# A change to a kernel

A Trainium2 kernel in raw Bass. Each change is traced through the code before it is run; then its result is given, and at the end why.

## The inputs

From the reference program:

~~~python
D_MODEL = 1024
BATCH = 1
SEQ = 512
DEPTH = 1
N_HEADS = 8
QK_NOPE_DIM = 64
QK_ROPE_DIM = 32
V_HEAD_DIM = 64
Q_LORA_RANK = 256
KV_LORA_RANK = 128
ATTN_WIDTH = N_HEADS * V_HEAD_DIM
CONV_WIDTH = 512
CONV_K = 3
N_BRANCH = 2
BRANCH_WIDTH = 512
D_FF = 2816
N_SUB = 3
ROPE_THETA = 10000.0
Q_BLOCK = 128
EPS = 1e-6
IN_COLS = Q_LORA_RANK + KV_LORA_RANK + QK_ROPE_DIM + 3 * CONV_WIDTH + N_BRANCH * D_MODEL
GRID_W = 64
CTX_LEN = 256
D_FOURIER = 256
FOURIER_GROUPS = 4
D_CONV = 256
CONV_WIDTH_2 = 31
N_NA_HEADS = 8
NA_HEAD_DIM = 64
D_NA = N_NA_HEADS * NA_HEAD_DIM
WIN_ROWS = 8
WIN_COLS = 16
QKV_START = D_FOURIER + 2 * D_CONV
KV_START = QKV_START + D_NA
D_IN = QKV_START + 3 * D_NA
D_MIX = D_FOURIER + D_CONV + D_NA
D_FF_2 = 4 * D_MODEL
N_MOD = 6
RMS_EPS = 1e-6
LN_EPS = 1e-5
_drawn_inputs = setup_inputs
def setup_inputs(seed=0):
    out = dict(first_inputs(seed))
    for name, value in second_inputs(seed + 1).items():
        if name != "x":
            out[name + "_2"] = value
    return out
def setup_inputs(seed=0):
    import zlib
    import numpy as np
    out = dict(_drawn_inputs(seed))
    spreads = {}
    factors = {'b_ada': 2.979,
     'q_a_norm': 8.0,
     'kv_a_norm': 8.0,
     'q_norm_nope': 8.0,
     'k_norm_nope': 8.0,
     'q_norm_rope': 8.0,
     'k_norm_rope': 8.0,
     'norm1_g_2': 4.511,
     'conv_dw_b_2': 30.781,
     'conv_norm_g_2': 20.909,
     'conv_norm_b_2': 49.707,
     'conv_pw_b_2': 44.007,
     'na_rpb_2': 8.0,
     'norm2_g_2': 3.664}
    for name, (base, spread) in spreads.items():
        noise = np.random.default_rng([zlib.crc32(name.encode()), seed]).standard_normal(out[name].shape)
        drawn = base * np.exp(spread * noise) if base else spread * noise
        out[name] = __import__('jax').numpy.asarray(drawn.astype(out[name].dtype))
    for name, factor in factors.items():
        out[name] = (out[name] * factor).astype(out[name].dtype)
    return out
~~~

## The kernel

This version passes the check below. Parts that the changes do not touch are left out, as marked.

~~~python
import numpy as np
import concourse.bass as bass
from concourse import mybir
from contextlib import ExitStack, contextmanager
F32 = mybir.dt.float32
F32R = mybir.dt.float32r
I32 = mybir.dt.int32
ALU = mybir.AluOpType
ACT = mybir.ActivationFunctionType
AX = mybir.AxisListType
P = 128
D = 1024
KC = D // P
S = 512
TT = S // P
CTX = 256
FF = 2816
EPS, LN_EPS = 1e-6, 1e-5
H = 8
DN, DR, DV = 64, 32, 64
DQ = DN + DR
QR, KR = 256, 128
CW, CK = 512, 3
COLS, ROWS = 64, 8
WIN = 16
QC = 16
KW = 32
NEAR = (0, QC // 2, QC // 2 + WIN, 2 * WIN)
VARIANT = (0, 1, 1, 2)
RPB_R, RPB_C = 2 * ROWS - 1, 2 * WIN - 1
SPAN = (ROWS - 1) * RPB_C + KW + WIN
BIAS_BANKS = (2, 3, 5)
SPAN_IN = SPAN - SPAN % 16
CW2, CK2 = 256, 31
PAD2 = CK2 // 2
DH = 64
NEG = -1e30
ROUND = 1.5 * 2.0 ** 23
HALF_TURN = float(np.float32(np.pi)) - 2.0 ** -22
TURN = (6.28125, 0.0019354820251464844, -1.7484555314695172e-07)
RING = 4
LEAD = 3
STRIP = KC * P
GEM = 256
GEM_RING = 4
FOLD = GEM // 32
FFN_PARTS = [(0, 8), (8, 8), (16, 6)]
FFN_STRIPS = sum(2 * n + KC for _, n in FFN_PARTS)
U_FFN0 = 0
U_LATENT = U_FFN0 + FFN_STRIPS
U_CONV = U_LATENT + 4
U_GATE = U_CONV + 12
U_BRANCH = U_GATE + 16
U_OUT = U_BRANCH + KC
U_FFN1 = U_OUT + KC
U_CTX = U_FFN1 + FFN_STRIPS
U_IN2 = U_CTX + 8
U_OUT2 = U_IN2 + 18
U_MLP = U_OUT2 + KC
MLP_PARTS = 4
STRIPS = U_MLP + MLP_PARTS * 2 * KC
V_NORM, V_N1G, V_N2G, V_FIN = 0, 24, 32, 40
V_QA, V_KVA, V_DWB, V_LNG, V_LNB, V_PWB, V_CONV, V_ROWS = 48, 50, 51, 53, 55, 57, 59, 71
# ... lines 64 to 66 left out
class Tally:
    def __init__(self, sem):
        self.sem, self.n, self.it, self.per, self.start = sem, 0, None, 0, 0
    def enter(self, it, per):
        self.it, self.per, self.start = it, per, self.n
    def leave(self, times):
        assert self.n == self.start + self.per, (self.sem, self.n, self.start, self.per)
        self.n, self.it = self.start + self.per * times, None
    def add(self, k=1):
        self.n += k
        return self.n if self.it is None else self.it * self.per + self.n
@contextmanager
def loop(eng, times, *tallies):
    if times == 1:
        yield 0
        return
    with eng.Fori(0, times) as it:
        for t, per in tallies:
            t.enter(it, per)
        yield it
        for t, per in tallies:
            t.leave(times)
def block_pair_kernel(nc, a, out):
    with ExitStack() as ctx:
        place = [(nc.sbuf_base + 63) // 64 * 64]
        def sb(name, shape, dt=F32, over=None):
            size = int(np.prod(shape[1:])) * 4
            offset = place[0] if over is None else over
            if over is None:
                place[0] += (size + 63) // 64 * 64
            t = nc.alloc_sbuf_tensor_at(name, shape, dt, offset=offset)
            where[name] = offset
            return t
        where = {}
        X = sb("X", [P, KC * S])
        H_HI = sb("H_HI", [P, KC * S], F32R)
        H_LO = sb("H_LO", [P, KC * S], F32R)
        place[0] += 64
        A_HI = sb("A_HI", [P, KC * S], F32R)
        A_LO = sb("A_LO", [P, KC * S], F32R)
        RAW = sb("RAW", [P, RING * STRIP])
        W_HI = sb("W_HI", [P, RING * STRIP], F32R)
        W_LO = sb("W_LO", [P, RING * STRIP], F32R)
        COL1 = sb("COL1", [P, V_ROWS + 1])
        CRAW = sb("CRAW", [P, 3 * KC])
        COL2 = sb("COL2", [P, M_CTX])
        COL3 = sb("COL3", [P, 2 * CK2])
        CSIL = sb("CSIL", [P, 3 * KC])
        IDENT = sb("IDENT", [P, P])
        ONES = sb("ONES", [P, P])
        FLIP = sb("FLIP", [P, P])
        SUM32 = sb("SUM32", [P, 32])
        MOD = sb("MOD", [P, M_COLS])
        AMOD = sb("AMOD", [P, A_COLS])
        GHALF = sb("GHALF", [P, 3 * KC])
        CONST = sb("CONST", [P, 4])
        STAT = sb("STAT", [P, 256])
        FOLDED = sb("FOLDED", [P, M_COLS * 4])
        SQ = sb("SQ", [P, 2 * S])
        UN = sb("UN", [P, 2 * S])
        NRM = sb("NRM", [P, 4 * S], over=where["SQ"])
        RINV = sb("RINV", [P, S])
        DIAG = sb("DIAG", [P, S], over=where["RINV"])
        RMS = sb("RMS", [P, 2 * TT])
        SG = sb("SG", [P, 2 * S], over=where["SQ"])
        HF = sb("HF", [P, 2 * S], over=where["UN"])
        SSUM = sb("SSUM", [P, S])
        scratch = place[0]
        assert scratch + 60 * 1024 <= nc.sbuf_usable_end, (scratch, nc.sbuf_usable_end)
        GBUF = sb("GBUF", [P, GEM_RING * KC * GEM], over=scratch)
        GACC = sb("GACC", [P, 2 * GEM], over=scratch + GEM_RING * KC * GEM * 4)
        PBUF = sb("PBUF", [P, 3 * KC * GEM], over=scratch + 35 * 1024)
        GTURN = sb("GTURN", [P, GEM], over=where["GACC"] + 2 * GEM * 4)
        GATES = sb("GATES", [P, 2 * KC * S], over=scratch)
        XV = sb("XV", [P, 4 * S], over=scratch)
        UPAD = S + CK - 1
        UB = sb("UB", [P, 4 * UPAD], over=scratch + 4 * S * 4)
        QTOK = sb("QTOK", [P, TT * H * DQ], over=scratch + 2 * KC * S * 4)
        KTOK = sb("KTOK", [P, TT * H * DQ], over=where["QTOK"] + TT * H * DQ * 4)
        KRF = sb("KRF", [DR, S], over=where["QTOK"])
        V = sb("V", [P, TT * H * DV], over=where["QTOK"])
        small = [where["KTOK"] + TT * H * DQ * 4]
        def small_sb(name, shape, dt=F32):
            t = sb(name, shape, dt, over=small[0])
            small[0] += (int(np.prod(shape[1:])) * 4 + 31) // 32 * 32
            assert small[0] <= nc.sbuf_usable_end
            return t
        POS = small_sb("POS", [P, TT], I32)
        FREQ = small_sb("FREQ", [P, DR // 2])
        HEADW = small_sb("HEADW", [P, 2 * DN + 2 * DR])
        KRT = small_sb("KRT", [P, TT * DR])
        CAUSAL = small_sb("CAUSAL", [P, P])
        ANGLE = small_sb("ANGLE", [P, 3 * TT * DR // 2])
        COS = small_sb("COS", [P, TT * DR // 2])
        SIN = small_sb("SIN", [P, TT * DR // 2])
        UQ = sb("UQ", [P, 2 * H * DQ], over=where["A_HI"])
        CKVT = sb("CKVT", [P, S], over=where["A_HI"] + 2 * H * DQ * 4)
        UKV = sb("UKV", [P, H * (DN + DV)], over=where["A_LO"])
        CQT = sb("CQT", [P, 2 * S], over=where["A_LO"] + H * (DN + DV) * 4)
        QT = sb("QT", [DQ, H * S], over=where["H_HI"])
        KT = sb("KT", [DQ, H * S], over=where["H_LO"])
        PROB = sb("PROB", [P, 4 * S], over=where["V"] + TT * H * DV * 4)
        PT = sb("PT", [P, 3 * S], over=where["PROB"] + 4 * S * 4)
        assert where["PT"] + 3 * S * 4 <= where["KTOK"] + TT * H * DQ * 4
        TQ0 = sb("TQ0", [P, H * DQ], over=where["SQ"])
        TQ1 = sb("TQ1", [P, H * DQ], over=where["UN"])
        CTOK = sb("CTOK", [P, 2 * D], over=scratch + 51 * 1024)
        C_HI = sb("C_HI", [P, KC * CTX], F32R, over=scratch + 35 * 1024)
        C_LO = sb("C_LO", [P, KC * CTX], F32R, over=scratch + 43 * 1024)
        KEYS = S + CTX
        KT2 = sb("KT2", [P, 4 * KEYS], over=scratch)
        QZ = sb("QZ", [P, 8 * S], over=scratch + 12 * 1024)
        VT = sb("VT", [P, 2 * TT * ROWS * KW], over=scratch + 28 * 1024)
        VW = sb("VW", [P, 8 * H * DH], over=scratch + 36 * 1024)
        VTC = sb("VTC", [P, 4 * CTX], over=scratch + 52 * 1024)
        VC = sb("VC", [P, 2 * H * DH], over=scratch + 56 * 1024)
        MASK = sb("MASK", [P, 3 * KW], over=scratch + 60 * 1024)
        assert scratch + 60 * 1024 + 3 * KW * 4 <= nc.sbuf_usable_end
        TCOS = sb("TCOS", [P, TT * S], over=where["A_HI"])
        TSIN = sb("TSIN", [P, TT * S], over=where["A_LO"])
        UT = sb("UT", [P, 2 * S], over=where["A_HI"] + 4 * S * 4)
        FT = sb("FT", [P, 2 * S], over=where["A_HI"] + 4 * S * 4)
        ACC = sb("ACC", [P, 2 * S], over=where["A_HI"] + 6 * S * 4)
        CPAD = S + CK2 - 1
        CV = sb("CV", [P, 2 * CPAD], over=where["A_LO"] + 4 * S * 4)
        DFEAT = sb("DFEAT", [P, 2 * P], over=where["CV"] + 2 * CPAD * 4 // 64 * 64 + 64)
        WF = sb("WF", [P, 2 * 2 * P], over=where["DFEAT"] + 2 * P * 4)
        assert where["WF"] + 4 * P * 4 <= where["A_LO"] + KC * S * 4
        PW = sb("PW", [P, 2 * CW2], over=where["RINV"])
        BIAS = sb("BIAS", [P, 3 * H * ROWS * KW], over=where["H_HI"])
        RPB = sb("RPB", [P, H * SPAN_IN + 16], over=where["H_LO"] + 4 * S * 4)
        assert where["RPB"] + H * SPAN_IN * 4 + 64 == where["A_HI"]
        CSQ = sb("CSQ", [P, 2 * S], over=where["CV"])
        UC = sb("UC", [P, TT * S], over=where["SQ"])
        PT2 = sb("PT2", [P, 3 * S], over=where["RPB"])
        PROB2 = sb("PROB2", [P, 4 * S], over=where["SQ"])
        XTOK = sb("XTOK", [P, TT * D], over=where["A_HI"])
        ROWS1 = sb("ROWS1", [V_ROWS, P], over=where["A_LO"])
        ROWS2 = sb("ROWS2", [M_CTX, P], over=where["A_LO"] + 512)
        ROWS3 = sb("ROWS3", [2 * CK2, P], over=where["A_LO"] + 1024)
        GROW = sb("GROW", [1, 3 * GEM], over=where["A_LO"] + 2048)
        YT = sb("YT", [P, KC * S], over=where["H_HI"])
        YTOK = sb("YTOK", [P, TT * D], over=where["A_HI"])
        bank = [ctx.enter_context(nc.psum_tensor(f"bank{i}", [P, S], F32)) for i in range(8)]
        def sem(name):
            return ctx.enter_context(nc.semaphore(name))
        raw_in = [sem(f"raw_in{i}") for i in range(RING)]
# ... lines 214 to 303 left out
        ft_act = sem("ft_act")
        ft_dve = sem("ft_dve")
        rpb_turned = sem("rpb_turned")
        bias_ready = sem("bias_ready")
        vw_turned = sem("vw_turned")
        vw_act = sem("vw_act")
        vw_dve = sem("vw_dve")
        mix_done = sem("mix_done")
        mix_hi = sem("mix_hi")
        y_ready = sem("y_ready")
        y_turned = sem("y_turned")
        y_scaled = sem("y_scaled")
        ytok_act = sem("ytok_act")
        ytok_dve = sem("ytok_dve")
        out_done = sem("out_done")
        def chunk(t, k, n=S):
            return t[:, bass.ds(k * n, n)]
        def heads(t):
            return t.rearrange("p (h d) -> p h d", h=H)
        def soft(n, i):
            return STAT[:, 128 + n % 4 * 3 + i:128 + n % 4 * 3 + i + 1]
        def by_rows(t):
            return t.rearrange("p (r j c) -> p j r c", r=ROWS, j=TT)
        def by_tiles(t):
            return t.rearrange("p (j r c) -> p j r c", j=TT, r=ROWS)
        def window_values(n):
            if n >= 8:
                return chunk(VC, n - 8)
            c, half = n // 2, n % 2
            return VW[:, half * 4 * S:(half + 1) * 4 * S].rearrange("p (t f) -> p t f", t=4)[:, :, c * P:(c + 1) * P]
        def window_bank(n):
            b = bank[4 + n % 4][:, :]
            return b if n >= 8 else b.rearrange("p (t f) -> p t f", t=4)
        def strip_of(t, slot):
            return t[:, slot * STRIP:(slot + 1) * STRIP]
        def rows_of(w):
            return w.rearrange("(k p) n -> p k n", p=P)
        w13 = [rows_of(a["ffn_w13"][0, f]) for f in range(2)]
        w2 = [rows_of(a["ffn_w2"][0, f]) for f in range(2)]
        w_in, w_out = rows_of(a["w_in"][0]), rows_of(a["w_out"][0])
        w_branch = rows_of(a["w_branch"][0].rearrange("g k d -> (g k) d"))
        w_ada, ada_2 = rows_of(a["w_ada"][0]), rows_of(a["ada_w_2"][0])
        w_in2, w_out2 = rows_of(a["w_in_2"][0]), rows_of(a["w_out_2"][0])
        w_mlp1, w_mlp2 = rows_of(a["mlp_w1_2"][0]), rows_of(a["mlp_w2_2"][0])
        def gem_ffn0(seq):
            return lambda it, g: it * GEM_RING + (seq + g)
        def gem_up1(part):
            def tile(it, g):
                return it * 2 + (T_ADA + g // 2 + (4 * part if g % 2 else 8 + 8 * part))
            return tile
        def gem_down1(part):
            return lambda it, g: T_ADA + 12 + 8 * part + g
        GEM_PLAN = [[(8, gem_ffn0(8), 4, gem_ffn0(16)), (8, gem_ffn0(20), 4, gem_ffn0(28)), (4, gem_ffn0(32), 0, None)],
                    [(8, gem_up1(0), 4, gem_down1(0)), (8, gem_up1(1), 4, gem_down1(1)), (0, None, 0, None)]]
        GEM_AFTER = (0, 2, 4, 6)
        def up_turn(ups, chunks):
            return 2 if not ups else GEM_RING if ups == chunks else chunks
        T_ADA = 9 * D // GEM
        T_2 = T_ADA + 6 * D // GEM
        rpb = nc.dram_tensor("rpb_padded", (2 * WIN + H * RPB_R * RPB_C,), F32, kind="Internal").ap()
# ... lines 364 to 366 left out
        def _(sp):
            def load_strip(u, slot, src):
                dst = strip_of(RAW, slot)[:, 0:src.shape[1] * src.shape[2]]
                sp.wait_ge(lo_ready, u + 1)
                sp.dma_start(dst.rearrange("p (k n) -> p k n", k=src.shape[1]), src).then_inc(raw_in[slot], 16)
            def load_gem(slot, src):
                dst = GBUF[:, slot * KC * GEM:(slot + 1) * KC * GEM].rearrange("p (k n) -> p k n", k=KC)
                sp.dma_start(dst, src).then_inc(gem_in[slot], 16)
            def load_strips(u0, count, src):
                with loop(sp, count // RING) as it:
                    for j in range(RING):
                        load_strip(it * RING + (u0 + j), (u0 + j) % RING, src(it * RING + j))
            def load_gem_after(slot, seq, src):
                sp.wait_ge(gem_done, seq - (GEM_RING - 1))
                load_gem(slot, src)
            def load_ffn(u, f, seq, w13, w2, src):
                for part, (c0, chunks) in enumerate(FFN_PARTS):
                    ups, tile_up, downs, tile_down = GEM_PLAN[f][part]
                    per = up_turn(ups, chunks)
                    def turn(it, first=0):
                        for j in range(2 * per):
                            col = (it * per + (j // 2 + c0)) * P + (j % 2) * FF
                            if j >= first:
                                load_strip(it * 2 * per + (u + j), (u + j) % RING, w13[:, :, bass.ds(col, P)])
                            if ups and j % 2 and j // 2 < GEM_RING:
                                load_gem_after(j // 2, it * GEM_RING + (seq + j // 2), src(tile_up(it, j // 2)))
                    if u == U_FFN0:
                        turn(0, LEAD)
                        for it in range(1, chunks // per):
                            turn(it)
                    else:
                        with loop(sp, chunks // per) as it:
                            turn(it)
# ... lines 400 to 406 left out
            def rows(dst, names):
                at = 0
                for name in names:
                    v = a[name]
                    flat = v.rearrange(" ".join("abc"[:len(v.shape)]) + " -> (" + " ".join("abc"[:len(v.shape)]) + ")") if len(v.shape) > 1 else v
                    n = int(np.prod(v.shape)) // P
                    sp.dma_start(dst[at:at + n, :], flat.rearrange("(r p) -> r p", p=P)).then_inc(rows_in, 16)
                    at += n
            def ada(t):
                return w_ada[:, :, bass.ds(t * GEM, GEM)]
            def ada2(t):
                return ada_2[:, :, bass.ds((t - T_ADA) * GEM, GEM)]
            with nc.allow_non_contiguous_dma(reason="1024 numbers, 8 to a partition"):
                for i, name in enumerate(("c", "c_2", "c_ctx_2")):
# ... lines 421 to 448 left out
            for name, n in (("q_norm_nope", DN), ("k_norm_nope", DN), ("q_norm_rope", DR), ("k_norm_rope", DR)):
                sp.dma_start(HEADW[:, at:at + n], a[name].to_broadcast([P, n])).then_inc(head_in, 16)
                at += n
            for j, cols in enumerate((P, P, P, DR)):
# ... lines 453 to 467 left out
            load_ffn(U_FFN1, 1, T_ADA, w13[1], w2[1], ada2)
            load_strips(U_CTX, 8, lambda m: w_in2[:, :, bass.ds(m * P + 10 * P, P)])
            for s, col in enumerate(IN2_COLS):
                load_strip(U_IN2 + s, (U_IN2 + s) % RING, w_in2[:, :, col:col + P])
                if s == 8:
# ... lines 473 to 479 left out
                    sp.dma_start(PW[:, :].rearrange("p (k n) -> p k n", k=2), rows_of(a["conv_pw_w_2"][0])).then_inc(table_in, 16)
            load_strips(U_OUT2, RING, lambda m: w_out2[:, :, bass.ds(m * P, P)])
            sp.wait_ge(strip_done, U_OUT2 + RING)
            sp.wait_ge(rpb_in, 16 * 3)
            for r in range(ROWS):
                src = bass.AP(rpb.tensor, r * RPB_C, [[1, QC], [RPB_R * RPB_C, H], [1, SPAN_IN]])
                sp.dma_start(RPB[r * QC:(r + 1) * QC, 0:H * SPAN_IN].rearrange("p (h c) -> p h c", h=H), src).then_inc(table_in, 16)
            load_strips(U_OUT2 + RING, RING, lambda m: w_out2[:, :, bass.ds((m + RING) * P, P)])
            for part in range(MLP_PARTS):
                u = U_MLP + 2 * KC * part
                load_strips(u, KC, lambda m: w_mlp1[:, :, bass.ds(m * P + part * D, P)])
                load_strips(u + KC, KC, lambda m: w_mlp2[:, part * KC:(part + 1) * KC, bass.ds(m * P, P)])
            for t in range(TT):
                sp.wait_ge(ytok_act, t + 1)
# ... lines 494 to 497 left out
        def _(pool):
# ... lines 499 to 501 left out
            pool.memset(CONST[:, 1:2], LN_EPS).then_inc(const_ready, 1)
            pool.memset(RPB[:, H * SPAN_IN:], 0.0)
            pool.memset(SSUM[:, :], 0.0).then_inc(pool_seq, 1)
            pool.wait_ge(pool_seq, 1)
# ... lines 506 to 520 left out
            def sum_squares(clear):
                if clear:
                    pool.wait_ge(stat_ready, clear)
                    pool.memset(SSUM[:, :], 0.0).then_inc(pool_seq, 1)
                    seq.add()
                pool.wait_ge(pool_seq, seq.n)
                for k in range(KC - 1):
                    pool.wait_ge(sq_ready, sq.add())
                    pool.tensor_tensor(SSUM[:, :], SSUM[:, :], SQ[:, k % 2 * S:(k % 2 + 1) * S], ALU.add).then_inc(pool_seq, 1)
                    pool.wait_ge(pool_seq, seq.add())
                    pool.sem_inc(sq_used, 1)
                sq.add()
            sum_squares(0)
            for norms in range(1, 4):
                sum_squares(norms)
            pool.wait_ge(stat_ready, 4)
            pool.memset(QZ[:, :], 0.0).then_inc(zeros_ready, 1)
            for norms in range(4, 6):
                sum_squares(norms)
        @block.tensor
        def _(pe):
            def wait_strip(u):
                pe.wait_ge(lo_ready, u + (1 + RING))
                pe.wait_ge(bank_free, u + 1)
            def products(dst, slot, blocks, hi, lo, n, cols=P, first=True, last=True):
                for i, (b, k) in enumerate(blocks):
                    w_hi = W_HI[:, slot * STRIP + b * cols:slot * STRIP + (b + 1) * cols]
                    w_lo = W_LO[:, slot * STRIP + b * cols:slot * STRIP + (b + 1) * cols]
                    x_hi, x_lo = hi[:, k * n:(k + 1) * n], lo[:, k * n:(k + 1) * n]
                    pe.matmul(dst, w_hi, x_hi, start=first and i == 0, stop=False)
                    pe.matmul(dst, w_hi, x_lo, start=False, stop=False)
                    mm = pe.matmul(dst, w_lo, x_hi, start=False, stop=last and i == len(blocks) - 1)
                return mm
            def strip(u, slot, hi, lo, chunks=KC, n=S, cols=P, each=None):
                wait_strip(u)
                for k in range(chunks):
                    if each is not None:
                        pe.wait_ge(each[0], each[1] + k + 1)
                    mm = products(bank[slot][0:cols, 0:n], slot, [(k, k)], hi, lo, n, cols,
                                  first=k == 0, last=k == chunks - 1)
                mm.then_inc(strip_done, 1)
            def strips(u0, count, hi, lo, chunks=KC, n=S, each=None):
                with loop(pe, count // RING) as it:
                    for j in range(RING):
                        strip(it * RING + (u0 + j), (u0 + j) % RING, hi, lo, chunks, n, each=each if j == 0 else None)
            def first_strips(u0, hi, lo, each):
                for j in range(LEAD):
                    wait_strip(u0 + j)
                slots = [(u0 + j) % RING for j in range(LEAD)]
                for k in range(KC):
                    at = [slice(s * STRIP + k * P, s * STRIP + (k + 1) * P) for s in slots]
                    pe.wait_ge(each[0], each[1] + k + 1)
                    for s, cut in zip(slots, at):
                        pe.matmul(bank[s][:, :], W_HI[:, cut], chunk(hi, k), start=k == 0, stop=False)
                        pe.matmul(bank[s][:, :], W_LO[:, cut], chunk(hi, k), start=False, stop=False)
                    pe.wait_ge(each[2], each[3] + k + 1)
                    for s, cut in zip(slots, at):
                        mm = pe.matmul(bank[s][:, :], W_HI[:, cut], chunk(lo, k), start=False, stop=k == KC - 1)
                        if k == KC - 1:
                            mm.then_inc(strip_done, 1)
            def new_strips(u0, count, hi, lo, each):
                first_strips(u0, hi, lo, each)
                strip(u0 + LEAD, (u0 + LEAD) % RING, hi, lo)
                strips(u0 + RING, count - RING, hi, lo)
            sq, sq_last, diag = Tally(sq_used), Tally(sq_ready), Tally(diag_ready)
            h, nhi, alo = Tally(h_ready), Tally(nhi_ready), Tally(alo_ready)
            h.n = alo.n = 2
            pe.sem_inc(strip_done, RING)
            def keep_warm(count, b=7):
                for _ in range(count):
                    pe.matmul(bank[b][:, 0:P], IDENT[:, :], ONES[:, :], start=True, stop=True)
            def stat(b=4, warm=4):
                pe.wait_ge(sq_used, sq.add(KC - 1))
                for t in range(TT):
                    pe.matmul(bank[b][:, t:t + 1], SSUM[:, t * P:(t + 1) * P], ONES[:, 0:1], start=t == 0, stop=False)
                keep_warm(warm)
                pe.wait_ge(sq_ready, sq_last.add(KC))
                for t in range(TT):
                    mm = pe.matmul(bank[b][:, t:t + 1], SQ[:, S + t * P:S + (t + 1) * P], ONES[:, 0:1], start=False, stop=t == TT - 1)
                mm.then_inc(stat_ready, 1)
            def spread(warm=4):
                keep_warm(warm)
                for t in range(TT):
                    pe.wait_ge(diag_ready, diag.add())
                    mm = pe.matmul(bank[4][:, t * P:(t + 1) * P], ONES[:, :], DIAG[:, t * P:(t + 1) * P], start=True, stop=True)
                mm.then_inc(rinv_ready, 1)
                keep_warm(2 * warm)
            def fold(c0, c1, tiles):
                pe.wait_ge(gem_done, tiles)
                for r in range(4):
                    mm = pe.matmul(bank[5][32 * r:32 * r + 32, c0:c1], SUM32[:, :],
                                   FOLDED[:, 4 * c0 + r:4 * c1:4], start=True, stop=True)
                mm.then_inc(mod_summed, 1)
            def normed():
                return nhi_ready, nhi.add(KC) - KC, h_ready, h.add(KC) - KC
            def widened(chunks):
                return alo_ready, alo.add(chunks) - chunks
            def ffn(u, after_up, after_down):
                for i, (_, chunks) in enumerate(FFN_PARTS):
                    if i == 0:
                        new_strips(u, 2 * chunks, H_HI, H_LO, normed())
                    else:
                        strips(u, 2 * chunks, H_HI, H_LO)
                    u += 2 * chunks
                    after_up[i]()
                    strips(u, KC, A_HI, A_LO, chunks, each=widened(chunks))
                    u += KC
                    after_down[i]()
# ... lines 629 to 658 left out
            def mixer1():
# ... lines 660 to 702 left out
                def scores(n, dst):
                    h, i = n // TT, n % TT
                    pe.matmul(dst[:, 0:(i + 1) * P], QT[:, h * S + i * P:h * S + (i + 1) * P], KT[:, h * S:h * S + (i + 1) * P],
                              start=True, stop=False)
                    return pe.matmul(dst[:, i * P:(i + 1) * P], IDENT[:, :], CAUSAL[:, :], start=False, stop=True)
                def make_values(step):
                    if step != 3:
                        return
                    for n in range(2 * H, 2 * H + TT):
                        t = n - 2 * H
                        pe.wait_ge((turn_act, turn_dve)[n % 2], n // 2 - 1)
                        pe.matmul(bank[4 + n % 4][:, :], CKVT[:, t * P:(t + 1) * P],
                                  UKV[:, :].rearrange("p (h d) -> p h d", h=H)[:, :, DN:], start=True, stop=True).then_inc(turned, 1)
                    pe.wait_ge(turn_act, H + TT // 2)
                    pe.wait_ge(turn_dve, H + TT // 2)
                attend(0, scores, lambda n: n % TT + 1, PROB, PT,
                       lambda n, k: V[:, (k * H + n // TT) * DV:(k * H + n // TT + 1) * DV], make_values)
                with loop(pe, KC // RING) as it:
                    for j in range(RING):
# ... lines 722 to 724 left out
                        products(bank[slot][:, :], slot, [(k, k) for k in range(4)], A_HI, A_LO, S)
                        products(bank[4 + slot][:, :], slot, [(k, k) for k in range(4, KC)], A_HI, A_LO, S).then_inc(strip_done, 1)
                new_strips(U_OUT, KC, H_HI, H_LO, (mhi_ready, 0, mlo_ready, 0))
            def context():
                fold(M_CTX, M_COLS, T_2)
                pe.wait_ge(ctx_ready, 2)
                for i, b in enumerate((4, 6, 7, 5)):
                    if b == 5:
                        pe.wait_ge(ctx_mod, 1)
                    for k in (2 * i, 2 * i + 1):
                        for t in range(2):
                            mm = pe.transpose(bank[b][:, k % 2 * CTX + t * P:k % 2 * CTX + (t + 1) * P],
                                              CTOK[:, t * D + k * P:t * D + (k + 1) * P], IDENT[:, :])
                    mm.then_inc(ctx_turned, 1)
# ... lines 739 to 746 left out
                def turn_values(c):
                    for n in (2 * c, 2 * c + 1):
                        if n >= 4:
                            pe.wait_ge((vw_act, vw_dve)[n % 2], n // 2 - 1)
                        for i in range(4):
                            tile = n % 2 * 4 + i
                            mm = pe.transpose(bank[4 + n % 4][:, i * P:(i + 1) * P],
                                              VT[:, (c % 2 * 8 + tile) * P:(c % 2 * 8 + tile + 1) * P], IDENT[:, :])
                        mm.then_inc(vw_turned, 1)
# ... lines 756 to 783 left out
                def over_tokens(c, tiles=range(TT)):
                    for t in tiles:
                        for i, table in enumerate((TCOS, TSIN)):
                            at = t * S + (2 * c + i) * P
                            mm = pe.matmul(bank[c][:, :], UC[:, at:at + P], chunk(table, t), start=t + i == 0, stop=t + i == TT)
                    if tiles[-1] == TT - 1:
                        mm.then_inc(ft_done, 1)
                def turn_biases(heads):
                    for h in heads:
                        if h >= 3:
                            pe.wait_ge(bias_ready, h - 2)
                        pe.matmul(bank[BIAS_BANKS[h % 3]][:, 0:SPAN], FLIP[:, :], RPB[:, h * SPAN_IN:h * SPAN_IN + SPAN],
                                  start=True, stop=True).then_inc(rpb_turned, 1)
# ... lines 797 to 809 left out
                def make_outputs(step):
                    if step == 3:
                        pe.wait_ge(act_ready, 2)
                        for i, (w, x) in enumerate(((PW, ACC), (WF, FT))):
                            for m in range(2):
                                for c in range(2):
                                    mm = pe.matmul(bank[4 + 2 * i + m][:, :], w[:, (2 * c + m) * P:(2 * c + m + 1) * P], chunk(x, c),
                                                   start=c == 0, stop=c == 1)
                                mm.then_inc(mix_done, 1)
                        pe.wait_ge(mixed, 6)
                    if step == 5:
                        pe.wait_ge(mixed, 8)
                def scores(n, dst):
                    h, j = n // TT, n % TT
                    c = h // 2
                    if n == 1:
                        pe.wait_ge(ft_dve, 1)
                    if n == 2:
                        pe.wait_ge(bias_ready, H)
                    q = QZ[:, h * S + j * P:h * S + (j + 1) * P]
                    near = KT2[:, c * KEYS:c * KEYS + S].rearrange("p (r c) -> p r c", r=ROWS)[:, :, NEAR[j]:NEAR[j] + KW]
                    pe.matmul(dst[:, 0:CTX], q, near, start=True, stop=True)
                    return pe.matmul(dst[:, CTX:], q, KT2[:, c * KEYS + S:(c + 1) * KEYS], start=True, stop=True)
                def values(n, k):
                    h, j = n // TT, n % TT
                    if k < 2:
                        return VW[:, ((2 * j + k) * H + h) * DH:((2 * j + k) * H + h + 1) * DH]
                    return VC[:, ((k - 2) * H + h) * DH:((k - 2) * H + h + 1) * DH]
# ... lines 838 to 856 left out
            def turn_back(half):
                for t in range(TT):
                    if t == TT - 1 and half:
                        pe.wait_ge(std_ready, 6)
                    for k in range(4 * half, 4 * half + 4):
                        if t == 0:
                            pe.wait_ge(y_ready, k + 1)
                        mm = pe.transpose(bank[4 - 4 * half + t][:, k % 4 * P:(k % 4 + 1) * P],
                                          YT[:, k * S + t * P:k * S + (t + 1) * P], IDENT[:, :])
                    mm.then_inc(y_turned, 1)
            def nothing():
                pass
            def modulate(i):
                pe.wait_ge(pe_gem_in[i], 16)
                for k in range(KC):
                    mm = pe.matmul(bank[(6, 7, 5)[i]][0:1, 0:GEM], CSIL[:, C_1 + k:C_1 + k + 1],
                                   PBUF[:, (i * KC + k) * GEM:(i * KC + k + 1) * GEM], start=k == 0, stop=k == KC - 1)
                mm.then_inc(pe_gem_done, 1)
# ... lines 875 to 911 left out
        def _(act):
            def split_hi(u, slot, turn):
                act.wait_ge(raw_in[slot], turn * 16 + 16)
                act.wait_ge(strip_done, u + 1)
                act.activation(strip_of(W_HI, slot), strip_of(RAW, slot), ACT.Copy).then_inc(hi_ready, 1)
            def split_next(u0, it, j):
                u = u0 + j + LEAD
                if not isinstance(it, int) or it * RING + u < STRIPS:
                    split_hi(it * RING + u, u % RING, it + u // RING)
            silu, ahi, un = Tally(silu_ready), Tally(ahi_ready), Tally(un_ready)
            std, nhi, hsum = Tally(stat_ready), Tally(nhi_ready), Tally(head_sum)
            def square(k, j):
                act.activation(SQ[:, j * S:(j + 1) * S], chunk(X, k), ACT.Square).then_inc(sq_ready, 1)
            def token_rms(b=4):
                act.wait_ge(stat_ready, std.add())
                act.activation(RMS[:, 0:TT], bank[b][:, 0:TT], ACT.Sqrt, bias=CONST[:, 0:1], scale=1.0 / D).then_inc(std_ready, 1)
            def norm(shift, between=None):
                for k in range(KC):
                    act.wait_ge(un_ready, un.add())
                    act.activation(chunk(H_HI, k), chunk(NRM, k % 4), ACT.Identity,
                                   bias=MOD[:, shift + k:shift + k + 1]).then_inc(nhi_ready, 1)
                    if between is not None and k % 2:
                        between(k // 2)
            def ffn_up(u0, chunks):
                with loop(act, chunks // 2) as it:
                    for p in range(2):
                        split_next(u0, it, 2 * p)
                        split_next(u0, it, 2 * p + 1)
                        g = u0 + 2 * p
                        act.wait_ge(strip_done, it * RING + (g + 1 + RING))
                        act.activation(SG[:, p * S:(p + 1) * S], bank[g % RING][:, :], ACT.Silu).then_inc(silu_ready, 1)
                        act.wait_ge(bank_free, it * RING + (g + 2 + RING))
                        act.activation(chunk(A_HI, it * 2 + p), HF[:, p * S:(p + 1) * S], ACT.Copy).then_inc(ahi_ready, 1)
            def down(u0, squares):
                if squares:
# ... lines 947 to 978 left out
            def mixer1():
# ... lines 980 to 1027 left out
                def values():
                    for n in range(2 * H, 2 * H + TT, 2):
                        act.wait_ge(turned, n + 1)
                        act.activation(chunk(V, n - 2 * H), bank[4 + n % 4][:, :], ACT.Copy).then_inc(turn_act, 1)
                attend(0, lambda n: (n % TT + 1) * P, PROB, PT,
                       lambda c, src: act.activation(chunk(A_HI, c), src, ACT.Copy), values)
                with loop(act, KC // RING) as it:
                    for j in range(RING):
                        split_next(U_BRANCH, it, j)
                        act.wait_ge(merged, it * RING + (j + 1))
                        act.activation(chunk(H_HI, it * RING + j), UN[:, j % 2 * S:(j % 2 + 1) * S], ACT.Copy).then_inc(mhi_ready, 1)
                down(U_OUT, 2 * (KC - 1))
            def mixer2():
                act.wait_ge(gem_done, T_2)
                def context_strip(s):
                    split_next(U_CTX, 0, s)
                    act.wait_ge(strip_done, U_CTX + s + 1 + RING)
                    dst = KT2[:, s * KEYS + S:(s + 1) * KEYS] if s < 4 else chunk(VTC, s - 4, CTX)
                    act.activation(dst, bank[(U_CTX + s) % RING][:, 0:CTX], ACT.Copy).then_inc(bank_free, 1)
# ... lines 1047 to 1051 left out
                def turned_values(n):
                    act.wait_ge(vw_turned, n + 1)
                    act.activation(window_values(n), window_bank(n), ACT.Copy).then_inc(vw_act, 1)
# ... lines 1055 to 1101 left out
                def outputs():
                    for i, m in enumerate((2, 3, 0, 1)):
                        act.wait_ge(mix_done, i + 1)
                        if m < 2:
                            ins = act.activation(chunk(A_HI, m), bank[4 + i][:, :], ACT.Copy)
                        else:
                            ins = act.activation(chunk(A_HI, m), bank[4 + i][:, :], ACT.Identity,
                                                 bias=COL1[:, V_PWB + m - 2:V_PWB + m - 1])
                        ins.then_inc(mix_hi, 1)
# ... lines 1111 to 1142 left out
            for u in range(LEAD):
                act.wait_ge(raw_in[u], 16)
                act.activation(strip_of(W_HI, u), strip_of(RAW, u), ACT.Copy).then_inc(hi_ready, 1)
            for i in range(3):
                act.wait_ge(pe_gem_done, i + 1)
# ... lines 1148 to 1185 left out
        def _(dve):
            seq = Tally(dve_seq)
            def after(ins):
                ins.then_inc(dve_seq, 1)
                dve.wait_ge(dve_seq, seq.add())
            def split_lo(u, slot):
                dve.wait_ge(hi_ready, u + 1)
                dve.tensor_tensor(strip_of(W_LO, slot), strip_of(RAW, slot), strip_of(W_HI, slot).bitcast(F32),
                                  ALU.subtract).then_inc(lo_ready, 1)
            def split_next(u0, it, j, per=RING):
                u = u0 + j + LEAD
                if not isinstance(it, int) or it * per + u < STRIPS:
                    split_lo(it * per + u, u % RING)
# ... lines 1199 to 1203 left out
            gem_of = [Tally(gem_in[i]) for i in range(GEM_RING)]
            def gem_tile(slot, vec, at):
                g = GBUF[:, slot * KC * GEM:(slot + 1) * KC * GEM]
                acc = GACC[:, 0:GEM], GACC[:, GEM:]
# ... lines 1208 to 1220 left out
                return dve.tensor_reduce(FOLDED[:, bass.ds(at * FOLD, FOLD)],
                                         GTURN[:, :].rearrange("p (b i) -> p b i", i=32), AX.X, ALU.add)
            def gem_step(slot, seq_no, vec, at, also=None):
                dve.wait_ge(gem_in[slot], gem_of[slot].add(16))
                if not isinstance(seq_no, int) or seq_no:
                    dve.wait_ge(gem_done, seq_no)
                if also is not None:
                    after(gem_tile(slot, also, at + (T_2 - T_ADA)))
                gem_tile(slot, vec, at).then_inc(gem_done, 1)
            summed = [0]
            def mod_columns(c0, c1, bias):
                summed[0] += 1
                dve.wait_ge(mod_summed, summed[0])
                after(dve.tensor_tensor(MOD[:, c0:c1], bank[5][:, c0:c1], COL2[:, bias:bias + c1 - c0], ALU.add))
            def factors(dst, scale, weight):
                return dve.scalar_tensor_tensor(out=AMOD[:, dst:dst + KC], in0=MOD[:, scale:scale + KC], scalar=1.0,
                                                in1=COL1[:, weight:weight + KC], op0=ALU.add, op1=ALU.mult)
            def half_gate(i):
                return dve.tensor_scalar(GHALF[:, i * KC:(i + 1) * KC], MOD[:, i * 24 + 16:i * 24 + 24], 0.5, None, ALU.mult)
            def token_factors():
                dve.wait_ge(std_ready, std.add())
                after(dve.reciprocal(RMS[:, TT:], RMS[:, 0:TT]))
                for t in range(TT):
                    dve.tensor_scalar(DIAG[:, t * P:(t + 1) * P], IDENT[:, :], RMS[:, TT + t:TT + t + 1], None,
                                      ALU.mult).then_inc(diag_ready, 1)
            def norm(factor, shift, between=None):
                dve.wait_ge(rinv_ready, rinv.add())
                start = h_own.n
                def normed(k):
                    if k >= 4:
                        dve.wait_ge(h_ready, start + k - 3)
                    dve.scalar_tensor_tensor(out=chunk(NRM, k % 4), in0=chunk(X, k), scalar=AMOD[:, factor + k:factor + k + 1],
                                             in1=bank[4][:, :], op0=ALU.mult, op1=ALU.mult).then_inc(un_ready, 1)
                normed(0)
                normed(1)
                for k in range(KC):
                    dve.wait_ge(nhi_ready, nhi.add())
                    dve.scalar_tensor_tensor(out=chunk(H_LO, k), in0=chunk(NRM, k % 4), scalar=MOD[:, shift + k:shift + k + 1],
                                             in1=chunk(H_HI, k).bitcast(F32), op0=ALU.add, op1=ALU.subtract).then_inc(h_ready, 1)
                    h_own.add()
                    if k + 2 < KC:
# ... lines 1262 to 1264 left out
            def ffn_up(u0, chunks, ups, seq_no, vec, tile, also):
# ... lines 1266 to 1268 left out
                with loop(dve, chunks // per, (silu, per), (ahi, per), (alo_own, per), *gem) as it:
                    for c in range(per):
# ... lines 1271 to 1280 left out
                        dve.tensor_tensor(chunk(A_LO, it * per + c), HF[:, p * S:(p + 1) * S],
                                          chunk(A_HI, it * per + c).bitcast(F32), ALU.subtract).then_inc(alo_ready, 1)
                        if ups and c < GEM_RING:
                            gem_step(c, it * GEM_RING + (seq_no + c), vec, tile(it, c), also if c % 2 else None)
# ... lines 1285 to 1304 left out
            def ffn(u, f, seq_no, vec, gate0, also, after_up, after_down):
                for part, (_, chunks) in enumerate(FFN_PARTS):
                    ups, tile_up, downs, tile_down = GEM_PLAN[f][part]
                    ffn_up(u, chunks, ups, seq_no, vec, tile_up, also)
                    after_up[part]()
                    u, seq_no = u + 2 * chunks, seq_no + ups
                    down(u, GHALF, gate0, seq_no, vec, tile_down, GEM_AFTER if downs else ())
                    after_down[part]()
                    u, seq_no = u + KC, seq_no + downs
# ... lines 1314 to 1332 left out
            def mixer1():
                token_factors()
                norm(A_1 + KC, 24)
                for j in range(4):
# ... lines 1337 to 1339 left out
                    dve.tensor_copy((CQT[:, 0:S], CQT[:, S:2 * S], CKVT[:, :], KRF[:, :])[j],
                                    bank[(U_LATENT + j) % RING][0:cols, :]).then_inc(bank_free, 1)
                ub = [UB[:, j * UPAD:(j + 1) * UPAD] for j in range(4)]
                for j in range(4):
# ... lines 1344 to 1403 left out
                def over_heads(ap, heads=H):
                    return ap.unsqueeze(1).to_broadcast([P, heads, ap.shape[1]])
                def over_features(ap, n):
                    return ap.unsqueeze(2).to_broadcast([P, ap.shape[1], n])
                def scaled(x, inv, w):
                    after(dve.tensor_tensor(x, x, over_features(inv, x.shape[2]), ALU.mult))
                    after(dve.tensor_tensor(x, x, over_heads(w, x.shape[1]), ALU.mult))
                def rotated(x, t, tmp):
                    heads = x.shape[1]
                    cos, sin = (over_heads(chunk(z, t, DR // 2), heads) for z in (COS, SIN))
                    x1, x2 = x[:, :, 0:DR // 2], x[:, :, DR // 2:]
                    m = [tmp[:, i * heads * DR // 2:(i + 1) * heads * DR // 2].rearrange("p (h d) -> p h d", h=heads) for i in range(4)]
                    dve.tensor_tensor(m[0], x1, cos, ALU.mult)
                    dve.tensor_tensor(m[1], x2, sin, ALU.mult)
                    dve.tensor_tensor(m[2], x2, cos, ALU.mult)
                    after(dve.tensor_tensor(m[3], x1, sin, ALU.mult))
                    dve.tensor_tensor(x1, m[0], m[1], ALU.subtract)
                    after(dve.tensor_tensor(x2, m[2], m[3], ALU.add))
# ... lines 1422 to 1446 left out
                def values():
                    for n in range(2 * H + 1, 2 * H + TT, 2):
                        dve.wait_ge(turned, n + 1)
                        dve.tensor_copy(chunk(V, n - 2 * H), bank[4 + n % 4][:, :]).then_inc(turn_dve, 1)
# ... lines 1451 to 1477 left out
                def convolve(count):
                    for c, t in taps[:count]:
                        tap, v = COL3[:, 2 * t + c:2 * t + c + 1], cv[c][:, t:t + S]
                        if t == 0:
                            ins = dve.tensor_scalar(chunk(ACC, c), v, tap, COL1[:, V_DWB + c:V_DWB + c + 1], ALU.mult, ALU.add)
                        else:
                            ins = dve.scalar_tensor_tensor(out=chunk(ACC, c), in0=v, scalar=tap, in1=chunk(ACC, c),
                                                           op0=ALU.mult, op1=ALU.add)
                        after(ins)
                        if t == CK2 - 1:
                            dve.sem_inc(conv_ready, 1)
                    del taps[:count]
                def turned_values(n):
                    dve.wait_ge(vw_turned, n + 1)
                    dve.tensor_copy(window_values(n), window_bank(n)).then_inc(vw_dve, 1)
# ... lines 1493 to 1518 left out
                def biases(heads):
                    for h in heads:
                        dve.wait_ge(rpb_turned, h + 1)
                        span = bank[BIAS_BANKS[h % 3]][:, 0:SPAN]
                        for v in range(3):
                            first = WIN - v * WIN // 2
                            ins = dve.tensor_tensor(chunk(BIAS, v * H + h, ROWS * KW).rearrange("p (k c) -> p k c", k=ROWS),
                                                    bass.AP(span.tensor, span.offset + first, [span.ap[0], [RPB_C, ROWS], [1, KW]]),
                                                    MASK[:, v * KW:(v + 1) * KW].unsqueeze(1).to_broadcast([P, ROWS, KW]), ALU.add)
                        ins.then_inc(bias_ready, 1)
# ... lines 1529 to 1536 left out
                def outputs():
                    for i, m in enumerate((2, 3, 0, 1)):
                        dve.wait_ge(mix_hi, i + 1)
                        lo, hi = chunk(A_LO, m), chunk(A_HI, m).bitcast(F32)
                        if m < 2:
                            ins = dve.tensor_tensor(lo, bank[4 + i][:, :], hi, ALU.subtract)
                        else:
                            ins = dve.scalar_tensor_tensor(out=lo, in0=bank[4 + i][:, :], scalar=COL1[:, V_PWB + m - 2:V_PWB + m - 1],
                                                           in1=hi, op0=ALU.add, op1=ALU.subtract)
                        ins.then_inc(mixed, 1)
                def biased(n, scores):
                    h, j = n // TT, n % TT
                    return dve.tensor_tensor(scores[:, 0:ROWS * KW], scores[:, 0:ROWS * KW],
                                             chunk(BIAS, VARIANT[j] * H + h, ROWS * KW), ALU.add)
# ... lines 1551 to 1572 left out
            def nothing():
                pass
            def first_gate():
                mod_columns(16, 24, 16)
                after(half_gate(0))
            def mixer_modulation():
                mod_columns(24, 64, 24)
                factors(A_1 + KC, 24 + KC, V_NORM + KC)
                after(factors(A_1 + 2 * KC, 48 + KC, V_NORM + 2 * KC))
            def last_gate():
                mod_columns(64, M_2, 64)
                after(half_gate(2))
            def second_modulation():
                mod_columns(M_2, M_CTX, M_2)
                factors(A_2, M_2 + KC, V_N1G)
                after(factors(A_2 + KC, M_2 + 4 * KC, V_N2G))
            def context_rms():
                dve.wait_ge(ctx_std, 1)
                after(dve.reciprocal(STAT[:, 204:206], STAT[:, 200:202]))
                for j in range(2):
                    dve.tensor_scalar(CTOK[:, j * D:(j + 1) * D], CTOK[:, j * D:(j + 1) * D], STAT[:, 204 + j:205 + j], None,
                                      ALU.mult).then_inc(ctx_ready, 1)
# ... lines 1595 to 1638 left out
_INS = ["x", "c", "positions", "w_ada", "b_ada", "norm_w", "ffn_w13", "ffn_w2", "w_in", "q_a_norm", "w_uq", "kv_a_norm",
# ... lines 1640 to 1643 left out
def constants():
# ... lines 1645 to 1657 left out
    return {
        "rope_freq": np.tile(f.astype(np.float32), (P, 1)),
# ... lines 1660 to 1664 left out
def kernel(**inputs):
# ... lines 1666 to 1670 left out
    for name, v in {**given, **constants()}.items():
        arrays[f"in_{name}"] = v
        aps[name] = nc.dram_tensor(f"in_{name}", v.shape, mybir.dt.from_np(v.dtype), kind="ExternalInput").ap()
    out = nc.dram_tensor("out_0", (1, S, D), F32, kind="ExternalOutput").ap()
# ... lines 1675 to 1678 left out
~~~

## The check

Each version is built for the chip and then run in the instruction-level simulator with its race detector on. The run must end, and the outputs must be finite and agree with the reference within bounds. A version can fail by a data race, a semaphore race, a deadlock, NaN or inf, wrong values, a read of memory that it has not written, or a refusal by the build. The simulator fills memory that was never written with NaN and refuses most reads of bytes that still belong to an earlier tile.

## Change 1, to the kernel above

~~~diff
--- before.py
+++ after.py
@@ -41,6 +41,8 @@
 RING = 4
 LEAD = 3
 STRIP = KC * P
+HS = S + 4
+WS = STRIP + 4
 GEM = 256
 GEM_RING = 4
 FOLD = GEM // 32
@@ -99,13 +101,13 @@
             return t
         where = {}
         X = sb("X", [P, KC * S])
-        H_HI = sb("H_HI", [P, KC * S], F32R)
-        H_LO = sb("H_LO", [P, KC * S], F32R)
+        H_HI = sb("H_HI", [P, KC * HS], F32R)
+        H_LO = sb("H_LO", [P, KC * HS], F32R)
         place[0] += 64
         A_HI = sb("A_HI", [P, KC * S], F32R)
         A_LO = sb("A_LO", [P, KC * S], F32R)
         RAW = sb("RAW", [P, RING * STRIP])
-        W_HI = sb("W_HI", [P, RING * STRIP], F32R)
+        W_HI = sb("W_HI", [P, RING * WS], F32R)
         W_LO = sb("W_LO", [P, RING * STRIP], F32R)
         COL1 = sb("COL1", [P, V_ROWS + 1])
         CRAW = sb("CRAW", [P, 3 * KC])
@@ -194,8 +196,8 @@
         assert where["WF"] + 4 * P * 4 <= where["A_LO"] + KC * S * 4
         PW = sb("PW", [P, 2 * CW2], over=where["RINV"])
         BIAS = sb("BIAS", [P, 3 * H * ROWS * KW], over=where["H_HI"])
-        RPB = sb("RPB", [P, H * SPAN_IN + 16], over=where["H_LO"] + 4 * S * 4)
-        assert where["RPB"] + H * SPAN_IN * 4 + 64 == where["A_HI"]
+        RPB = sb("RPB", [P, H * SPAN_IN + 16], over=where["A_HI"] - 64 - H * SPAN_IN * 4)
+        assert where["RPB"] + H * SPAN_IN * 4 + 64 <= where["A_HI"]
         CSQ = sb("CSQ", [P, 2 * S], over=where["CV"])
         UC = sb("UC", [P, TT * S], over=where["SQ"])
         PT2 = sb("PT2", [P, 3 * S], over=where["RPB"])
@@ -316,8 +318,10 @@
         ytok_act = sem("ytok_act")
         ytok_dve = sem("ytok_dve")
         out_done = sem("out_done")
+        def stride(t, n):
+            return HS if t is H_HI or t is H_LO else n
         def chunk(t, k, n=S):
-            return t[:, bass.ds(k * n, n)]
+            return t[:, bass.ds(k * stride(t, n), n)]
         def heads(t):
             return t.rearrange("p (h d) -> p h d", h=H)
         def soft(n, i):
@@ -335,7 +339,8 @@
             b = bank[4 + n % 4][:, :]
             return b if n >= 8 else b.rearrange("p (t f) -> p t f", t=4)
         def strip_of(t, slot):
-            return t[:, slot * STRIP:(slot + 1) * STRIP]
+            at = slot * (WS if t is W_HI else STRIP)
+            return t[:, at:at + STRIP]
         def rows_of(w):
             return w.rearrange("(k p) n -> p k n", p=P)
         w13 = [rows_of(a["ffn_w13"][0, f]) for f in range(2)]
@@ -544,9 +549,9 @@
                 pe.wait_ge(bank_free, u + 1)
             def products(dst, slot, blocks, hi, lo, n, cols=P, first=True, last=True):
                 for i, (b, k) in enumerate(blocks):
-                    w_hi = W_HI[:, slot * STRIP + b * cols:slot * STRIP + (b + 1) * cols]
+                    w_hi = W_HI[:, slot * WS + b * cols:slot * WS + (b + 1) * cols]
                     w_lo = W_LO[:, slot * STRIP + b * cols:slot * STRIP + (b + 1) * cols]
-                    x_hi, x_lo = hi[:, k * n:(k + 1) * n], lo[:, k * n:(k + 1) * n]
+                    x_hi, x_lo = chunk(hi, k, n), chunk(lo, k, n)
                     pe.matmul(dst, w_hi, x_hi, start=first and i == 0, stop=False)
                     pe.matmul(dst, w_hi, x_lo, start=False, stop=False)
                     mm = pe.matmul(dst, w_lo, x_hi, start=False, stop=last and i == len(blocks) - 1)
@@ -568,14 +573,14 @@
                     wait_strip(u0 + j)
                 slots = [(u0 + j) % RING for j in range(LEAD)]
                 for k in range(KC):
-                    at = [slice(s * STRIP + k * P, s * STRIP + (k + 1) * P) for s in slots]
+                    at = [(chunk(strip_of(W_HI, s), k, P), chunk(strip_of(W_LO, s), k, P)) for s in slots]
                     pe.wait_ge(each[0], each[1] + k + 1)
-                    for s, cut in zip(slots, at):
-                        pe.matmul(bank[s][:, :], W_HI[:, cut], chunk(hi, k), start=k == 0, stop=False)
-                        pe.matmul(bank[s][:, :], W_LO[:, cut], chunk(hi, k), start=False, stop=False)
+                    for s, (w_hi, w_lo) in zip(slots, at):
+                        pe.matmul(bank[s][:, :], w_hi, chunk(hi, k), start=k == 0, stop=False)
+                        pe.matmul(bank[s][:, :], w_lo, chunk(hi, k), start=False, stop=False)
                     pe.wait_ge(each[2], each[3] + k + 1)
-                    for s, cut in zip(slots, at):
-                        mm = pe.matmul(bank[s][:, :], W_HI[:, cut], chunk(lo, k), start=False, stop=k == KC - 1)
+                    for s, (w_hi, w_lo) in zip(slots, at):
+                        mm = pe.matmul(bank[s][:, :], w_hi, chunk(lo, k), start=False, stop=k == KC - 1)
                         if k == KC - 1:
                             mm.then_inc(strip_done, 1)
             def new_strips(u0, count, hi, lo, each):
~~~

### Trace

1. The hunks in diff order.
   - `HS = S + 4` = 516 and `WS = STRIP + 4` = 1028 are new strides in words.
   - `H_HI` and `H_LO` grow to `KC * HS`, and `W_HI` grows to `RING * WS`.
   - `RPB` moves to `where["A_HI"] - 64 - H * SPAN_IN * 4`, and its assert becomes `<=`.
   - `stride(t, n)` makes `chunk` step 516 words for `H_HI` and `H_LO` only.
   - `strip_of` steps 1028 words for `W_HI` only.
   - `products` indexes `W_HI` by `slot * WS` and takes x through `chunk`.
   - `first_strips` replaces the shared slice `cut` with a pair of access patterns.
   - No semaphore, wait or PSUM bank changes.

2. Space. `H_HI` goes from 16384 to 8·516·4 = 16512 bytes, and so does `H_LO`. `W_HI` goes to 4·1028·4 = 16448. All three are multiples of 64, so `scratch` rises by 128+128+64 = 320 bytes. Does it still fit?
   - The eight large buffers and the 64-byte gap were 131136.
   - `M_COLS` and `A_COLS` are defined in lines left out. The tile plan (60 tiles of two columns, plus 8 context tiles) suggests 120, 136 and 48 for `M_CTX`, `M_COLS` and `A_COLS`.
   - With those, COL1 through FOLDED add 320+128+512+256+128+1536+128+576+192+128+64+1024+2176 = 7168. SQ, UN, RINV, RMS and SSUM add 4096+4096+2048+64+2048 = 12352. The old `scratch` is about 150656 above the base.
   - The farthest end is MASK: 150656+61440+384 = 212480, now 212800. The Trainium skill's SBUF page gives about 208 KiB usable, 212992 bytes.
   - The remainder is 192 bytes less the base, which is not printed. The sum is tight but not shown to overflow.

3. Other ends inside scratch move with it. PBUF ends at 35840+24576 = 60416. The small tensors end near 57344+3168 = 60512. Both stay under 61440 and therefore below MASK's end.

4. RPB placement. `SPAN` = 7·31+32+16 = 265 and `SPAN_IN` = 256, so `H * SPAN_IN * 4` = 8192. `A_HI` = `H_LO` + 16512 + 64, so RPB starts at `H_LO` + 8320 and the asserted sum equals `A_HI` exactly. The 16-word tail occupies `A_HI`−64 to `A_HI`, the gap skipped by `place[0] += 64`. `H_LO` data ends by `A_HI`−64. Head 7 reads words 1792 to 2056, nine of them in that tail. `pool.memset(RPB[:, H * SPAN_IN:], 0.0)` writes the tail, and no `H_LO` chunk reaches it.

5. Does BIAS now run into RPB? BIAS is 3·8·8·32·4 = 24576 bytes from `H_HI`, so it ends at `H_LO` + 24576 − 16512 = `H_LO` + 8064. RPB begins at +8320, which leaves 256 bytes. PT2 takes 6144 bytes from RPB and ends before the tail.

6. Chunk boundaries in the overlays have shifted. BIAS block 16 (bytes 16384 to 17408) now covers the end of `H_HI` chunk 7 (14448 to 16496) and part of `H_LO` chunk 0. Could a bias write precede a last read of H? The RPB load is preceded by `sp.wait_ge(strip_done, U_OUT2 + RING)`. `pe.sem_inc(strip_done, RING)` starts the count at 4, so that value means every strip through U_IN2 has finished. `biases` then waits `rpb_turned`, which follows the PE reads of the RPB. The H strips are behind both.

7. QT and KT need 16384 bytes each, within their 16512-byte hosts. QT head 7 starts at 14336 and now touches chunk 6 (12384 to 14432) as well as chunk 7. A strip reads all eight chunks, so a per-chunk release of H before QT would not help any writer. The QT writes and their waits are left out. In the other direction, ACT rewrites `H_HI` after `act.wait_ge(merged, ...)`, downstream of the branch products, whose input A holds all the attention heads. All QT and KT reads come earlier in that chain. YT's 16384 bytes also fit in `H_HI`; it is filled by the final stage, after the last MLP up strips.

8. Do writers and readers of H agree? `norm` on ACT writes `chunk(H_HI, k)`: word 0 for k = 0, 2064 for k = 4, and 3612 to 4123 for k = 7, inside 4128. DVE writes `chunk(H_LO, k)` and rereads `chunk(H_HI, k).bitcast(F32)` with the same stride. PE reads `chunk(hi, k)` in `first_strips` and `chunk(hi, k, n)` in `products`. `new_strips(u, 2 * chunks, H_HI, H_LO, normed())` passes the tensors themselves, so the `is` test holds. The merge writes `chunk(H_HI, it * RING + j)`, and (it·4+j)·516 for it = 1, j = 3 is 3612. The matching `H_LO` write is in left-out lines.

9. A and C in `products`. For `A_HI`, `stride` returns n = 512, identical to the old `k * n`. For `C_HI` with n = 256, chunk 7 covers words 1792 to 2047, as before.

10. W. ACT writes `strip_of(W_HI, slot)`: starts 0, 1028, 2056, 3084, the last ending at 4108 of 4112. `products` reads `slot * WS + b * cols`; slot 3, b = 7 gives 3084+896 = 3980 to 4107. With `cols=DR`, block 7 starts 224 words into the strip and matches the packed RAW layout. `W_LO` and RAW keep 1024. DVE's subtract uses `strip_of` for all three, so each side has 1024 words.

11. `first_strips`: `strip_of(W_HI, s)` yields an access pattern, and `chunk` slices it with `bass.ds(k * 128, 128)`. Is that indexing valid? `ada` applies `bass.ds` to the rearranged pattern `w_ada` in the same way. The identity test is false for it, so its stride is P. For s = 1, k = 7 the read is 1028+896 = 1924 to 2051 in `W_HI` and 1920 to 2047 in `W_LO`. The matmul order, start and stop flags and both waits remain.

12. Legality and gaps. Strides of 2064 and 4112 bytes meet the element-size start rule on the Trainium skill's SBUF page. Dtypes and partition starts are unchanged. The four-word gaps lie between full 512-word or 1024-word reads, so none of the new accesses reads one as H or W.

13. The forecast is a pass. The riskiest new access is the PE read of padded H by `chunk(hi, k, n)`, closed by ACT's `chunk(H_HI, k)` and DVE's `chunk(H_LO, k)` using the same stride. The remaining doubt is the thin SBUF total with an unprinted base, followed by a direct H or W slice in left-out lines.

Verdict before the run: it passes the check (chance of passing: 84 in 100).

### Result

The version passed the check. It also gave the right result on a Trainium2 chip.

## Why change 1 passed

A near version read memory that it had not written, or went out of bounds:

~~~text
RuntimeError: Attempt to read data for sbuf tensor RPB_130 (id: 87) accessed memory that's potentially conflicting with
  - H_LO_51 (line 99, 
~~~

From that version to this one (the hunks that bear on the fault; 3 others are left out):

~~~diff
--- before.py
+++ after.py
@@ -104,9 +104,10 @@
         H_HI = sb("H_HI", [P, KC * HS], F32R)
         H_LO = sb("H_LO", [P, KC * HS], F32R)
+        place[0] += 64
         A_HI = sb("A_HI", [P, KC * S], F32R)
         A_LO = sb("A_LO", [P, KC * S], F32R)
         RAW = sb("RAW", [P, RING * STRIP])
         W_HI = sb("W_HI", [P, RING * WS], F32R)
-        W_LO = sb("W_LO", [P, RING * WS], F32R)
+        W_LO = sb("W_LO", [P, RING * STRIP], F32R)
         COL1 = sb("COL1", [P, V_ROWS + 1])
         CRAW = sb("CRAW", [P, 3 * KC])
@@ -196,5 +197,5 @@
         PW = sb("PW", [P, 2 * CW2], over=where["RINV"])
         BIAS = sb("BIAS", [P, 3 * H * ROWS * KW], over=where["H_HI"])
-        RPB = sb("RPB", [P, H * SPAN_IN + 16], over=where["H_LO"] + 4 * S * 4)
+        RPB = sb("RPB", [P, H * SPAN_IN + 16], over=where["A_HI"] - 64 - H * SPAN_IN * 4)
         assert where["RPB"] + H * SPAN_IN * 4 + 64 <= where["A_HI"]
         CSQ = sb("CSQ", [P, 2 * S], over=where["CV"])
~~~

The riskiest place is RPB's 16-word tail. `pool.memset(RPB[:, H * SPAN_IN:], 0.0)` writes it in the opening lines, and the table DMAs refill only `RPB[r * QC:(r + 1) * QC, 0:H * SPAN_IN]`. Head 7's matmul reads words 1792 to 2056, nine of them in the tail. The tail must therefore lie where no H write falls.

In the passing version `place[0] += 64` puts `A_HI` at `H_LO` + 16576, and `over=where["A_HI"] - 64 - H * SPAN_IN * 4` puts RPB at `H_LO` + 8320. The tail is then +16512 to +16576, just past `H_LO`'s 16512 bytes.

The near version had no gap and used `over=where["H_LO"] + 4 * S * 4`, that is +8192. Its tail was +16384 to +16448, inside `H_LO` chunk 7 (+14448 to +16496), which `norm` rewrites after the memset. Its assert still held: 16448 <= 16512. The message names RPB's read against `H_LO`; the read is likely head 7's in `turn_biases`.

The deciding rule comes from the stated check: most reads of bytes that still belong to another tile are refused. Before the change, `H_LO` was 16384 bytes, so the same +8192 placement put the tail in the gap.

The trace in hindsight. Step 4 decided it: it derived RPB at `H_LO` + 8320, the tail in the skipped 64 bytes, and head 7's nine tail words, exactly what the near version lost. Step 5's 256 bytes between BIAS and RPB recount correctly.

Step 2 rested on guessed `M_CTX`, `M_COLS` and `A_COLS` and an unprinted base; the build settles the doubt over space. Step 7 leaned on left-out lines for the QT writes, the attention order and YT, and step 8 left the merge's `H_LO` write open; the pass in the simulator and the right result on the chip settle these for this version.

To carry over. When a buffer is padded under a hand-placed overlay, recompute in bytes where the overlay's once-written tail lands against the host's new last chunk; an assert on the overlay's end does not show that the host leaves the tail alone.
